# A change to a kernel

A Trainium2 kernel in Tile for eight cores. Each change is traced through the code before it is run; then its result is given, and at the end why.

## The inputs

From the reference program:

~~~python
D_MODEL = 2048
BATCH = 1
SEQ = 256
DEPTH = 1
D_MIX = D_MODEL
HEAD_DIM = 128
ATT_HEADS = (D_MIX // 2) // HEAD_DIM
D_ATT = ATT_HEADS * HEAD_DIM
D_RNN = D_MIX - D_ATT
RNN_BLOCKS = 8
RNN_BLOCK = D_RNN // RNN_BLOCKS
CONV_WIDTH = 4
LRU_C = 8.0
Q_BLOCK = 128
COL_Q = 0
COL_K = COL_Q + D_ATT
COL_V = COL_K + D_ATT
COL_F = COL_V + D_ATT
COL_RX = COL_F + ATT_HEADS
COL_RG = COL_RX + D_RNN
D_IN_PROJ = COL_RG + D_RNN
N_GROUPS = 4
EXPERTS_PER_GROUP = 8
N_EXPERTS = N_GROUPS * EXPERTS_PER_GROUP
TOP_K_INNER = 2
D_EXPERT = D_MODEL // 8
D_PLE = 256
FORGET_BIAS_INIT = 2.0
EPS = 1e-6
kernel_name = "hymba_fox_rglru_hmoe_layer"
~~~

The reference program's inputs, by name, type and shape, before any split over the cores:

~~~text
x: bfloat16 [1, 256, 2048]
p: bfloat16 [1, 1, 256, 256]
mix_norm: bfloat16 [1, 2048]
w_in: bfloat16 [1, 2048, 5128]
b_forget: bfloat16 [1, 8]
q_norm: bfloat16 [1, 128]
k_norm: bfloat16 [1, 128]
conv_w: bfloat16 [1, 4, 1024]
conv_b: bfloat16 [1, 1024]
w_rec_gate: bfloat16 [1, 8, 128, 128]
b_rec_gate: bfloat16 [1, 1024]
w_in_gate: bfloat16 [1, 8, 128, 128]
b_in_gate: bfloat16 [1, 1024]
lru_lambda: bfloat16 [1, 1024]
w_out: bfloat16 [1, 2048, 2048]
ffn_norm: bfloat16 [1, 2048]
w_router_group: bfloat16 [1, 2048, 4]
w_router_expert: bfloat16 [1, 2048, 32]
w_expert_gate: bfloat16 [1, 32, 2048, 256]
w_expert_up: bfloat16 [1, 32, 2048, 256]
w_expert_down: bfloat16 [1, 32, 256, 2048]
ple_norm: bfloat16 [1, 2048]
w_ple_gate: bfloat16 [1, 2048, 2048]
w_ple_up: bfloat16 [1, 256, 2048]
~~~

## The kernel

This version passes the check below. Parts that the changes do not touch are left out, as marked.

~~~python
# ... lines 1 to 7 stand in the diff
F32 = mybir.dt.float32
U32 = mybir.dt.uint32
I32 = mybir.dt.int32
AF = mybir.ActivationFunctionType
OP = mybir.AluOpType
AX = mybir.AxisListType
C8 = ("core_a", "core_b", "hbm")
SL = ("hbm", "core_a", "core_b")
# ... lines 16 to 22 stand in the diff
def input_shard_spec():
    return {
        "x": (None, None, "hbm"),
        "mix_norm": (None, "hbm"),
        "w_in": (None, "hbm", None),
# ... lines 28 to 42 left out
def col_slice(r):
    return (r % 2) * 4 + r // 2
def swap_with_pair(tc, nc, cc, dst, src, sem):
    for arm in tc.SwitchCoreId([mybir.EngineType.Pool], n=128):
        peer = get_hbm_peer(arm.pa)
        cc.remote_dma(dst, src, remote_sem=sem, pid=peer.peer_pid, routing_id=peer.peer_routing_id,
                      dma_engine_mask=peer.peer_dma_mask)
    cc.wait_inc(sem, 16, acquire=[dst])
def kernel(tc, ins, outs):
    nc = tc.nc
    ins = {k: v[tuple(slice(None) for _ in v.shape)] for k, v in ins.items()}
    out = outs[0]
    V, S, G, T = nc.vector, nc.scalar, nc.gpsimd, nc.tensor
    sync_dep = mybir.DependencyInfo(mybir.DependencyClass.Sync, mybir.DependencyReason.DATA)
    pid = nc.sync.partition_id()
    pidV = nc.vector.partition_id()
    pidG = nc.gpsimd.partition_id()
    with tc.sbuf_pool(name="w", bufs=1) as wp, tc.sbuf_pool(name="s", bufs=1) as sp, \
            tc.sbuf_pool(name="r", bufs=2) as rp, tc.psum_pool(name="ps", bufs=1) as pp, \
            tc.manual_schedule():
        def ps(tag, shape, dt=F32, name=None):
            return pp.tile(shape, dt, tag=tag, name=name or ("ps_" + tag))
        def st(shape, dt=F32, name=None, tag=None):
            return sp.tile(shape, dt, name=name, tag=tag or name)
        mrall = wp.tile([128, 8, 256], FH, name="mrall")
        maall = wp.tile([128, 8, 256], FH, name="maall")
# ... lines 69 to 79 stand in the diff
                s_ = next(semi)
                n = cc.remote_dma_broadcast_einops(dst, src, remote_sem=s_, repeat="R p f -> S p R f")
                return cc.wait_inc(s_, n, acquire=[dst])
            big = []
            def wload(o, i, after=None):
# ... lines 85 to 89 left out
                big.append(d)
                return d
            ld = nc.sync.dma_start
            S.preload_act_table_set(LNEXP)
# ... lines 94 to 96 left out
            e0 = wp.tile([128, 4096], BF, name="e0", tag="A0")
            x_sb = e0[:, 0:2048].rearrange("p (t c) -> p t c", t=2)
            e0f = e0[:, 2048:4096].bitcast(F32)
            e2 = wp.tile([128, 2048], F32, name="e2", tag="A2")
# ... lines 101 to 103 left out
            par3 = st([16, 128], BF, "par3")
# ... lines 105 to 109 left out
            wo = wp.tile([128, 16, 256], BF, name="wo", tag="A5")
# ... lines 111 to 113 left out
            gff = st([128, 256], BF, "gff")
            wr16 = st([128, 2, 36], BF, "wr16")
# ... lines 116 to 175 left out
            identf = st([128, 128], F32, "identf")
# ... lines 177 to 179 left out
            identb = st([128, 128], BF, "identb")
# ... lines 181 to 185 left out
            onesf = st([128, 128], F32, "onesf")
            G.memset(onesf[:], 1.0)
            identh = st([128, 128], FH, "identh")
            G.tensor_copy(identh[:], identf[:])
            maskb = st([128, 128], BF, "maskb")
            G.memset(maskb[:], 0.0)
            G.affine_select(out=maskb[:], in_=maskb[:], pattern=[[-1, 128]], compare_op=OP.is_ge,
                            fill=-1e30, base=0, channel_multiplier=1)
            ntri = st([128, 256], FH, "ntri")
            G.memset(ntri[:], -1.0)
            G.affine_select(out=ntri[:], in_=ntri[:], pattern=[[1, 256]], compare_op=OP.is_ge,
                            fill=0.0, base=0, channel_multiplier=-1)
            stri = st([128, 128], BF, "stri")
            G.memset(stri[:], 1.0)
            G.affine_select(out=stri[:], in_=stri[:], pattern=[[1, 128]], compare_op=OP.is_gt,
                            fill=0.0, base=0, channel_multiplier=-1)
            onesb = st([128, 128], BF, "onesb")
            G.memset(onesb[:], 1.0)
            iota32 = st([128, 32], F32, "iota32")
            G.iota(iota32[:], pattern=[[1, 32]], base=0, channel_multiplier=0, allow_small_or_imprecise_dtypes=True)
            iota1 = st([128, CAP], FH, "iota1")
            G.iota(iota1[:], pattern=[[1, CAP]], base=1, channel_multiplier=0, allow_small_or_imprecise_dtypes=True)
            iop1 = st([128, 2], F32, "iop1")
            G.iota(iop1[:], pattern=[[128, 2]], base=1, channel_multiplier=1, allow_small_or_imprecise_dtypes=True)
# ... lines 210 to 216 stand in the diff
            pidS = nc.scalar.partition_id()
            othS = 1 - pidS % 2
            pv_ps = ps("b2", [128, 8], BF, "pv_ps")
            T.transpose(pv_ps[:], par[:], identb[0:8, 0:8])
            gmix = st([128, 8], F32, "gmix")
            V.tensor_copy(gmix[:], pv_ps[:])
            xhl = wp.tile([128, 2, 8, 256], FH, name="xhl", tag="A1")
# ... lines 224 to 227 left out
            sqb = wp.tile([128, 2, 1024], BF, name="sqb", tag="A6")
            sqj = st([128, 256], BF, "sqj")
            sqk = st([128, 128], BF, "sqk")
            rx_ps = ps("b4", [128, 2, 256], F32, "rx_ps")
            rg_ps = ps("b5", [128, 2, 256], F32, "rg_ps")
            xtags = ("b0", "b1", "b6", "b7")
            def tp(j):
                tpx = ps(xtags[j % 4], [128, 256], BF, "tpx")
                for t in range(2):
                    T.transpose(tpx[:, t * 128:(t + 1) * 128], x_sb[:, t, j * 128:(j + 1) * 128], identb[:])
                S.activation(xh[:, j, :], tpx[:], AF.Copy, scale=gmix[:, j:j + 1])
# ... lines 239 to 243 left out
            V.scalar_tensor_tensor(out=sqb[:, 1, :], in0=x_sb[:, 1, :], scalar=1.0, in1=x_sb[:, 1, :], op0=OP.mult, op1=OP.mult,
                                   accum_out=ss[:, 1:2])
            swap_with_pair(tc, nc, cc, rcs[:], ss[:], next(semi))
# ... lines 247 to 261 left out
            pv2_ps = ps("b2", [128, 32], BF, "pv2_ps")
            rb_ps = ps("b0", [128, 256], F32, "rb_ps")
# ... lines 264 to 272 left out
            swap_with_pair(tc, nc, cc, rcr[:], snr[:], next(semi))
            rxs = e2[:, 1296:1555]
            gs = e2[:, 1556:1812]
# ... lines 276 to 296 left out
            qk_p = [ps(("b0", "b2")[t], [128, 512], F32, "qk_p%d" % t) for t in range(2)]
            vf_p = [ps(("b1", "b3")[t], [128, 264], F32, "vf_p%d" % t) for t in range(2)]
            snq = [e2[:, 512 + 392 * t:904 + 392 * t] for t in range(2)]
            def warm(bank, n, cols=256):
                w_ps = ps(bank, [128, cols], F32, "w_ps")
                for _ in range(n):
                    T.matmul(w_ps[:], identh[:], ntri[:, 0:cols], start=True, stop=True)
# ... lines 304 to 312 left out
            def send_qkv(t):
                S.activation(snq[t][:, 0:256].rearrange("p (j h c) -> p j h c", j=2, h=1), qkview(qk_p[t][:], othS), AF.Copy, scale=rstd[:, t:t + 1])
                V.tensor_scalar(out=snq[t][:, 256:384], in0=vf_p[t][:, bass.ds(othV * 128, 128)], scalar1=rstd[:, t:t + 1], scalar2=None, op0=OP.mult)
                sent[t] = V.tensor_scalar(out=snq[t][:, 384:392], in0=vf_p[t][:, 256:264], scalar1=rstd[:, t:t + 1], scalar2=None, op0=OP.mult)
                return swap_with_pair(tc, nc, cc, rcq[t][:], snq[t][:], next(semi))
            for k in range(8):
                mm1(0, k)
            V.tensor_tensor(out=rxs[:, 3:259], in0=rxs[:, 3:259], in1=rcr[:, 0, :], op=OP.add)
            y = st([128, 256], F32, "y", "T0")
            V.tensor_scalar(out=y[:], in0=rxs[:, 3:259], scalar1=pv[:, 4:5], scalar2=pv[:, 5:6], op0=OP.mult, op1=OP.add)
# ... lines 323 to 328 stand in the diff
            T.matmul(gt_ps[:, 0, :], wrg[:], y16[:], start=True, stop=True)
            T.matmul(gt_ps[:, 1, :], wig[:], y16[:], start=True, stop=True)
            send_qkv(0)
            g2 = e0f[:, 512:768]
            g3 = e0f[:, 768:1024]
            th = st([128, 2, 256], F32, "th", "U0")
            av = st([128, 256], F32, "av", "T1")
            t2 = st([128, 256], F32, "t2", "T2")
            S.activation(g2[:], gs[:], AF.Square)
            S.activation(th[:, 0, :], gt_ps[:, 0, :], AF.Tanh, scale=0.5, bias=hb[:, 0:1])
            S.activation(t2[:], th[:, 0, :], AF.Tanh, scale=kh[:, 0:1], bias=kh[:, 0:1])
            S.activation(av[:], th[:, 0, :], AF.Exp, scale=kh[:, 1:2], bias=kh[:, 1:2])
            V.tensor_scalar(out=g3[:], in0=g2[:], scalar1=0.044715, scalar2=1.0, op0=OP.mult, op1=OP.add)
            V.tensor_tensor(out=g3[:], in0=g3[:], in1=gs[:], op=OP.mult)
            S.activation(g3[:], g3[:], AF.Tanh, scale=0.7978845608028654)
            S.activation(th[:, 1, :], gt_ps[:, 1, :], AF.Tanh, scale=0.5, bias=hb[:, 1:2])
            S.preload_act_table_set(LNEXP)
            a2 = st([128, 256], F32, "a2", "T3")
            V.scalar_tensor_tensor(out=a2[:], in0=av[:], scalar=0.25, in1=av[:], op0=OP.mult, op1=OP.mult)
            s2 = st([128, 256], F32, "s2", "T4")
# ... lines 349 to 355 stand in the diff
                mm1(1, k)
            z = st([128, 2], F32, "z")
            zt = st([128, 2], F32, "zt")
            lf = st([128, 2], F32, "lf")
            lfh = st([128, 2, 2, 128], FH, "lfh", "U2")
            ms = st([128, 4], F32, "ms")
            msr = st([128, 4], F32, "msr")
            vt = st([128, 2, 128], FH, "vt")
            qs = [st([128, 2, 128], F32, "qs%d" % t) for t in range(2)]
            qn = [st([128, 2, 128], F32, "qn%d" % t) for t in range(2)]
            kT = st([128, 256], F32, "kT", "U3")
            qT = st([128, 256], F32, "qT", "U4")
            PT = st([128, 3, 128], FH, "PT")
            ma = st([128, 256], FH, "ma")
            bfp = bfg[:, bass.ds(pidV, 1)]
            def recv_qkv(t):
                V.scalar_tensor_tensor(out=qs[t][:].unsqueeze(2), in0=qkview(qk_p[t][:], ownV), scalar=rstd[:, t:t + 1],
                                       in1=rcq[t][:, 0:256].rearrange("p (j h c) -> p j h c", j=2, h=1), op0=OP.mult, op1=OP.add)
                V.scalar_tensor_tensor(out=z[:, t:t + 1], in0=vf_p[t][:, bass.ds(pidV + 256, 1)], scalar=rstd[:, t:t + 1],
                                       in1=rcq[t][:, bass.ds(pidV + 384, 1)], op0=OP.mult, op1=OP.add)
                V.scalar_tensor_tensor(out=sqk[:], in0=qs[t][:, 1, :], scalar=1.0, in1=qs[t][:, 1, :], op0=OP.mult, op1=OP.mult,
                                       accum_out=ms[:, 2 * t + 1:2 * t + 2])
                S.activation(sqj[:, 0:128], qs[t][:, 0, :], AF.Square, accum_out=ms[:, 2 * t:2 * t + 1])
# ... lines 379 to 389 left out
                tq = ps(("b7", "b5")[t], [128, 2, 128], F32, "tq%d" % t)
# ... lines 391 to 412 left out
            ph = [st([128, 128 * (b + 1)], FH, "ph%d" % b) for b in range(2)]
            def soft_max(b, lg):
                V.tensor_reduce(out=nm[b][:], in_=lg[:], axis=AX.X, op=OP.max, negate=True)
                S.activation(pr[b][:], lg[:], AF.Exp, bias=nm[b][:], accum_out=rs[b][:])
            def soft_div(b):
                V.reciprocal(ri[b][:], rs[b][:])
                V.tensor_scalar(out=ph[b][:], in0=pr[b][:], scalar1=ri[b][:], scalar2=None, op0=OP.mult)
                return ph[b]
            def attend(b, ph):
                pt_ps = ps("b6", [128, b + 1, 128], FH, "pt_ps%d" % b)
                for j in range(b + 1):
                    T.transpose(pt_ps[:, j, :], ph[:, j * 128:(j + 1) * 128], identh[:])
                S.copy(PT[:, b, :], pt_ps[:, 0, :])
                if b == 1:
                    V.tensor_copy(PT[:, 2, :], pt_ps[:, 1, :])
                at_ps = ps("b7", [128, 128], F32, "at_ps%d" % b)
                T.matmul(at_ps[:], vt[:, 0, :], PT[:, b, :], start=True, stop=(b == 0))
                if b == 1:
# ... lines 431 to 443 stand in the diff
            norm_qk(0)
# ... lines 445 to 513 stand in the diff
                wd.append(a)
            for pr_ in range(2):
                for ch in range(4):
                    cs = slice(ch * 512, ch * 512 + 512)
                    for g in (2 * pr_, 2 * pr_ + 1):
                        wload(wd[g][:, :, cs], wed[:, bass.ds(pid + 8 * g, 1), :, cs].rearrange("p e k d -> p (e k) d"))
            wpg = wp.tile([128, 16, 256], BF, name="wpg", tag="A4")
# ... lines 521 to 528 stand in the diff
            gix = st([128, 2, 8], U32, "gix")
            gne = st([128, 2, 4], F32, "gne")
            ge = st([128, 2, 4], F32, "ge")
            em = st([128, 2, 32], F32, "em")
            mx = st([128, 2, 8], F32, "mx")
            ix = st([128, 2, 8], U32, "ix")
            O = st([128, 2, 2, 32], F32, "O", "T8")
            sel = st([128, 2, 32], BF, "sel")
            r1t = st([128, 2, 1], F32, "r1t")
            a_ = []
            b_ = []
            for t in range(2):
# ... lines 541 to 547 stand in the diff
                    out=em[:, t, :].rearrange("p (g e) -> p g e", g=4), in0=gne[:, t, :].unsqueeze(2).to_broadcast([128, 4, 8]), scalar=-1e30,
                    in1=L[:, t, 8:40].rearrange("p (g e) -> p g e", g=4), op0=OP.mult, op1=OP.add))
            for t in range(2):
                a_.append(lambda t=t: V.max(mx[:, t, :], em[:, t, :]))
            for t in range(2):
                a_.append(lambda t=t: V.max_index(ix[:, t, :], mx[:, t, :], em[:, t, :]))
            for t in range(2):
                a_.append(lambda t=t: V.tensor_tensor(out=O[:, t], in0=iota32[:].unsqueeze(1).to_broadcast([128, 2, 32]),
                                                      in1=ix[:, t, 0:2].unsqueeze(2).to_broadcast([128, 2, 32]), op=OP.is_equal))
            a_.append(lambda: V.tensor_tensor(out=sel[:], in0=O[:, :, 0, :], in1=O[:, :, 1, :], op=OP.add))
            b_.append(lambda: V.tensor_scalar(out=r1x[:], in0=L[:, :, 40:41], scalar1=EPS, scalar2=None, op0=OP.add))
            b_.append(lambda: V.tensor_scalar(out=r1[:].bitcast(U32), in0=r1x[:].bitcast(U32), scalar1=1, scalar2=None, op0=OP.logical_shift_right))
            b_.append(lambda: V.tensor_scalar(out=r1[:].bitcast(I32), in0=r1[:].bitcast(I32), scalar1=-1.0, scalar2=float(0x5F3759DF), op0=OP.mult, op1=OP.add))
            for _ in range(2):
# ... lines 562 to 576 stand in the diff
            T.matmul(pos_ps[:, 1, :], stri[:], sel[:, 1], start=False, stop=True)
            gsum = st([128, 2], F32, "gsum")
            e21 = st([128, 2], F32, "e21")
            V.tensor_tensor(out=e21[:].unsqueeze(2), in0=mx[:, :, 1:2], in1=mx[:, :, 0:1], op=OP.subtract)
            for t in range(2):
# ... lines 582 to 597 stand in the diff
                gp = ps("b%d" % (jp % 4), [128, 2, 256], F32, "gp")
                for jj in range(2):
                    for t in range(2):
                        T.matmul(gp[:, jj, :], hall[t][:, jp, jj * 128:(jj + 1) * 128], Srs[:, t, :], start=(t == 0), stop=(t == 1))
                if jp % 2 == 0:
                    V.tensor_copy(xg[:, 2 * sj:2 * sj + 2, :], gp[:])
                else:
                    S.copy(xg[:, 2 * sj:2 * sj + 2, :], gp[:])
            den = st([128, 2], F32, "den")
            V.scalar_tensor_tensor(out=den[:], in0=e21[:], scalar=1.0, in1=gsum[:], op0=OP.add, op1=OP.mult)
            w12 = st([128, 2, 2], F32, "w12")
            V.reciprocal(w12[:, :, 0:1], den[:].unsqueeze(2))
            V.tensor_scalar(out=w12[:, :, 0:1], in0=w12[:, :, 0:1], scalar1=0.5, scalar2=None, op0=OP.mult)
            V.tensor_tensor(out=w12[:, :, 1:2], in0=w12[:, :, 0:1], in1=e21[:].unsqueeze(2), op=OP.mult)
            wmy = st([128, 2], F32, "wmy")
            Om = st([128, 2, 2, 4], F32, "Om", "U4")
            for t in range(2):
                V.tensor_tensor(out=Om[:, t].unsqueeze(3), in0=O[:, t].rearrange("p k (g e) -> p k g e", g=4)[:, :, :, bass.ds(pidV, 1)],
                                in1=w12[:, t].unsqueeze(2).to_broadcast([128, 2, 4]).unsqueeze(3), op=OP.mult)
            V.tensor_reduce(out=wmy[:], in_=Om[:], axis=AX.XY, op=OP.add)
# ... lines 618 to 626 stand in the diff
            V.scalar_tensor_tensor(out=pv1[:], in0=pm[:], scalar=CAP + 0.5, in1=sel[:], op0=OP.is_lt, op1=OP.mult)
            pv2 = st([128, 2, 32], F32, "pv2")
            V.tensor_tensor(out=pv2[:], in0=pm[:], in1=goff[:].rearrange("p g e -> p (g e)").unsqueeze(1).to_broadcast([128, 2, 32]), op=OP.add)
            V.tensor_tensor(out=pv2[:], in0=pv2[:], in1=pv1[:], op=OP.mult)
            slot = st([128, 2, 8], F32, "slot")
            V.tensor_reduce(out=slot[:], in_=pv2[:].rearrange("p t (g e) -> p t e g", g=4), axis=AX.X, op=OP.add)
            slh = st([128, 2, 8], FH, "slh")
            V.tensor_copy(slh[:], slot[:])
            hid = []
            wsl = st([128, 256], F32, "wsl", "T2")
            ScT = wp.tile([128, 2, 8, 256], BF, name="ScT", tag="A5")
            def slot_weights():
                ws_ps = ps("b7", [128, 256], F32, "ws_ps")
                for t in range(2):
                    T.matmul(ws_ps[:], wl[:, t, :], S01[:, t, :], start=(t == 0), stop=(t == 1))
                S.copy(wsl[:], ws_ps[:])
            sc16 = mrall
            def select_bcast(r):
                sc_ps = ps("b%d" % (6 + (r // 2) % 2), [128, 2, 256], F32, "sc_ps")
                for rr in range(2):
                    for t in range(2):
                        T.matmul(sc_ps[:, rr, t * 128:(t + 1) * 128], slh[:, t, r + rr:r + rr + 1].to_broadcast([128, 128]), identh[:], start=True, stop=True)
                S.copy(sc16[:, r:r + 2, :], sc_ps[:])
            def select_t(r):
                for hf in range(2):
                    V.tensor_scalar(out=ScT[:, hf, r:r + 2, :], in0=sc16[:, r:r + 2, :], scalar1=iop1[:, hf:hf + 1], scalar2=None, op0=OP.is_equal)
            def gateup(g):
                gs_ = slice(g * CAP, (g + 1) * CAP)
                gu = ps("b%d" % (4 + g % 2), [128, 4, CAP], F32, "gu%d" % g)
                for m in range(4):
                    for k in range(16):
                        T.matmul(gu[:, m, :], wgu[g][:, k, m * 128:(m + 1) * 128], xg[:, k, gs_], start=(k == 0), stop=(k == 15))
# ... lines 659 to 780 stand in the diff
~~~

## The check

Each version is built for the chip and then run in the instruction-level simulator with its race detector on. The run must end, and the outputs must be finite and agree with the reference within bounds. A version can fail by a data race, a semaphore race, a deadlock, NaN or inf, wrong values, a read of memory that it has not written, or a refusal by the build. The simulator fills memory that was never written with NaN and refuses most reads of bytes that still belong to an earlier tile. Tile gives a tile its slot at its first write; tiles of one tag take their slots in the order in which the code first writes them, while other ready work may be reordered; a deadlock over slots is found when the kernel is built.

## Change 1, to the kernel above

~~~diff
--- before.py
+++ after.py
@@ -1,7 +1,7 @@
 import numpy as np
 import concourse.bass as bass
 from concourse import mybir
-from concourse.replica_groups import get_hbm_peer
+from concourse.replica_groups import get_cc_xor_peer_info, get_hbm_peer
 RG = [list(range(8))]
 BF = mybir.dt.bfloat16
 FH = mybir.dt.float16
@@ -16,7 +16,7 @@
 EPS = 1e-6
 MIX_SCALE = 1.0 / 64.0
 CAP = 64
-RW = 42
+RW = 37
 DEPTH = 4
 LNEXP = "natural_log_exp_and_others"
 EXPS = "exp_and_others"
@@ -69,11 +69,12 @@
         rtall = wp.tile([128, 8, 2 * RW], F32, name="rtall")
         hall = [wp.tile([128, 8, 256], BF, name="hall%d" % t) for t in range(2)]
         yall = [wp.tile([128, 8, 256], BF, name="yall%d" % t) for t in range(2)]
-        pall = [wp.tile([128, 8, 258], BF, name="pall%d" % t) for t in range(2)]
+        pall = [wp.tile([128, 8, 256], BF, name="pall%d" % t) for t in range(2)]
+        pss = st([128, 8, 2], F32, "pss")
         rcs = st([128, 2], F32, "rcs")
         rcr = st([128, 2, 256], F32, "rcr")
         rcq = [st([128, 392], F32, "rcq%d" % t) for t in range(2)]
-        bufs = [mrall, maall, rtall, rcs, rcr] + hall + yall + pall + rcq
+        bufs = [mrall, maall, rtall, pss, rcs, rcr] + hall + yall + pall + rcq
         with tc.collective(replica_groups=RG, shared_outs=[b[:] for b in bufs], sems=len(bufs) + 2) as cc:
             semi = iter(cc.sems)
             def gather(dst, src):
@@ -210,7 +211,8 @@
             goff = st([128, 4, 8], F32, "goff")
             G.iota(goff[:], pattern=[[CAP, 4], [0, 8]], base=0, channel_multiplier=0, allow_small_or_imprecise_dtypes=True)
             rt = st([128, 2, RW], F32, "rt")
-            G.memset(rt[:], -1e30)
+            L = st([128, 2, 4 + RW], F32, "L")
+            G.memset(L[:, :, 0:4], -1e30)
             xc = wp.tile([128, 2, 256], BF, name="xc")
             G.tensor_copy(xc[:], x_sb[:, :, bass.ds((pidG // 2) * 256, 256)])
             ownV, othV = pidV % 2, 1 - pidV % 2
@@ -323,6 +325,8 @@
             for j in range(3):
                 V.scalar_tensor_tensor(out=y[:], in0=rxs[:, j:j + 256], scalar=pv[:, 1 + j:2 + j], in1=y[:], op0=OP.mult, op1=OP.add)
             V.tensor_tensor(out=gs[:], in0=gs[:], in1=rcr[:, 1, :], op=OP.add)
+            gsc = st([128, 256], F32, "gsc", "T6")
+            G.tensor_scalar(out=gsc[:], in0=gs[:], scalar1=0.5 * MIX_SCALE, scalar2=None, op0=OP.mult)
             y16 = st([128, 256], FH, "y16")
             S.copy(y16[:], y[:])
             gt_ps = ps("b6", [128, 2, 256], F32, "gt_ps")
@@ -349,7 +353,7 @@
             V.scalar_tensor_tensor(out=s2[:], in0=a2[:], scalar=0.25, in1=t2[:], op0=OP.add, op1=OP.mult)
             S.activation(s2[:], s2[:], AF.Ln, bias=tiny[:])
             S.activation(s2[:], s2[:], AF.Exp, scale=0.5)
-            V.scalar_tensor_tensor(out=g3[:], in0=g3[:], scalar=1.0, in1=gs[:], op0=OP.add, op1=OP.mult)
+            V.scalar_tensor_tensor(out=g3[:], in0=g3[:], scalar=1.0, in1=gsc[:], op0=OP.add, op1=OP.mult)
             iy = st([128, 256], F32, "iy", "T5")
             V.scalar_tensor_tensor(out=iy[:], in0=th[:, 1, :], scalar=1.0, in1=y[:], op0=OP.add, op1=OP.mult)
             for k in range(8):
@@ -431,13 +435,13 @@
                     T.matmul(at_ps[:], vt[:, 1, :], PT[:, 2, :], start=False, stop=True)
                 return V.tensor_scalar(out=ma[:, b * 128:(b + 1) * 128], in0=at_ps[:], scalar1=MIX_SCALE, scalar2=None, op0=OP.mult)
             recv_qkv(0)
-            uu = st([128, 256], F32, "uu", "T6")
+            uu = st([128, 256], F32, "uu", "T7")
             V.tensor_tensor(out=uu[:], in0=s2[:], in1=iy[:], op=OP.mult)
             hs = st([128, 256], F32, "hs", "T8")
             V.tensor_tensor_scan(out=hs[:], data0=av[:], data1=uu[:], initial=0.0, op0=OP.mult, op1=OP.add)
             send_qkv(1)
             mr = st([128, 256], FH, "mr")
-            V.scalar_tensor_tensor(out=mr[:], in0=g3[:], scalar=0.5 * MIX_SCALE, in1=hs[:], op0=OP.mult, op1=OP.mult)
+            G.tensor_tensor(out=mr[:], in0=g3[:], in1=hs[:], op=OP.mult)
             gather(mrall[:], mr[:])
             stream(8, sent[1])
             warm("b6", 8)
@@ -445,69 +449,95 @@
             lg0 = logits(0)
             recv_qkv(1)
             soft_max(0, lg0)
-            pv3_ps = ps("b4", [128, 16], BF, "pv3_ps")
-            T.transpose(pv3_ps[:], par3[:], identb[0:16, 0:16])
+            px_ps = ps("b4", [128, 528], BF, "px_ps")
+            T.transpose(px_ps[:, 512:528], par3[:], identb[0:16, 0:16])
+            for j in range(2):
+                for t in range(2):
+                    T.transpose(px_ps[:, j * 256 + t * 128:j * 256 + (t + 1) * 128], xc[:, t, j * 128:(j + 1) * 128], identb[:])
+            warm("b6", 6)
             norm_qk(1)
+            xcT = st([128, 2, 256], BF, "xcT")
+            S.copy(xcT[:].rearrange("p a b -> p (a b)"), px_ps[:, 0:512])
             ph0 = soft_div(0)
             lg1 = logits(1)
-            soft_max(1, lg1)
-            attend(0, ph0)
-            pv3 = st([128, 16], F32, "pv3")
-            V.tensor_copy(pv3[:], pv3_ps[:])
-            S.preload_act_table_set(EXPS)
-            ph1 = soft_div(1)
-            ho = [ps("b%d" % (2 + t), [128, 256], F32, "ho%d" % t) for t in range(2)]
+            hoT = [ps("b%d" % (2 + j), [128, 256], F32, "hoT%d" % j) for j in range(2)]
             def out_rnn(rr):
                 for r in rr:
-                    for t in range(2):
-                        T.matmul(ho[t][:], mrall[:, r, t * 128:(t + 1) * 128], wo[:, 8 + r, :], start=(r == 0), stop=False)
-            out_rnn(range(4))
-            ma_ready = attend(1, ph1)
+                    for j in range(2):
+                        T.matmul(hoT[j][:], wo[:, 8 + r, j * 128:(j + 1) * 128], mrall[:, r, :], start=(r == 0), stop=False)
+            pt_ps = ps("b6", [128, 2, 128], FH, "pt_ps")
+            T.transpose(pt_ps[:, 0, :], ph0[:], identh[:])
+            soft_max(1, lg1)
+            V.tensor_copy(PT[:, 0, :], pt_ps[:, 0, :])
+            out_rnn(range(1))
+            at0_ps = ps("b7", [128, 128], F32, "at0_ps")
+            T.matmul(at0_ps[:], vt[:, 0, :], PT[:, 0, :], start=True, stop=True)
+            V.tensor_scalar(out=ma[:, 0:128], in0=at0_ps[:], scalar1=MIX_SCALE, scalar2=None, op0=OP.mult)
+            pv3 = st([128, 16], F32, "pv3")
+            S.copy(pv3[:], px_ps[:, 512:528])
+            ph1 = soft_div(1)
+            out_rnn(range(1, 4))
+            pt1_ps = ps("b6", [128, 2, 128], FH, "pt1_ps")
+            for j in range(2):
+                T.transpose(pt1_ps[:, j, :], ph1[:, j * 128:(j + 1) * 128], identh[:])
+            S.copy(PT[:, 1, :], pt1_ps[:, 0, :])
+            V.tensor_copy(PT[:, 2, :], pt1_ps[:, 1, :])
+            out_rnn(range(4, 5))
+            at1_ps = ps("b7", [128, 128], F32, "at1_ps")
+            for j in range(2):
+                T.matmul(at1_ps[:], vt[:, j, :], PT[:, 1 + j, :], start=(j == 0), stop=(j == 1))
+            ma_ready = V.tensor_scalar(out=ma[:, 128:256], in0=at1_ps[:], scalar1=MIX_SCALE, scalar2=None, op0=OP.mult)
+            S.preload_act_table_set(EXPS)
             gather(maall[:], ma[:])
             stream(6, ma_ready)
-            out_rnn(range(4, 8))
+            out_rnn(range(5, 8))
+            wrf = st([128, 2, 36], F32, "wrf")
+            for j in range(2):
+                V.tensor_scalar(out=wrf[:, j, :], in0=wr16[:, j, :], scalar1=pv3[:, 2 + j:3 + j], scalar2=None, op0=OP.mult)
+            warm("b5", 6)
+            hT = st([128, 2, 256], F32, "hT", "U0")
+            hsq = st([128, 2, 256], F32, "hsq", "hsq")
+            h1b = st([128, 2, 256], BF, "h1b", "T4")
+            rl_ps = [ps(("b1", "b0")[t], [128, RW], F32, "rl_ps%d" % t) for t in range(2)]
+            def router(j, t):
+                T.matmul(rl_ps[t][:, 0:36], hT[:, j, t * 128:(t + 1) * 128], wrf[:, j, :], start=(j == 0), stop=(j == 1))
+            for j in range(2):
+                for r in range(8):
+                    T.matmul(hoT[j][:], wo[:, r, j * 128:(j + 1) * 128], maall[:, r, :], start=False, stop=(r == 7))
+                V.scalar_tensor_tensor(out=hT[:, j, :], in0=hoT[j][:], scalar=1.0 / MIX_SCALE, in1=xcT[:, j, :], op0=OP.mult, op1=OP.add)
+                S.activation(hsq[:, j, :], hT[:, j, :], AF.Square, scale=2048.0 ** -0.5)
+            for j in range(2):
+                for t in range(2):
+                    router(j, t)
+            h1_ps = [ps("b%d" % (4 + t), [128, 256], F32, "h1_ps%d" % t) for t in range(2)]
+            for t in range(2):
+                for j in range(2):
+                    T.matmul(rl_ps[t][:, 36:37], hsq[:, j, t * 128:(t + 1) * 128], onesf[:, 0:1], start=(j == 0), stop=(j == 1))
+            S.copy(rt[:, 0, :], rl_ps[0][:])
+            rt_ready = V.tensor_copy(rt[:, 1, :], rl_ps[1][:])
+            gather(rtall[:], rt[:].rearrange("p a b -> p (a b)"))
+            for t in range(2):
+                for j in range(2):
+                    T.transpose(h1_ps[t][:, j * 128:(j + 1) * 128], hT[:, j, t * 128:(t + 1) * 128], identf[:])
+                V.tensor_tensor(out=h1b[:, t, :], in0=h1_ps[t][:], in1=gff[:], op=OP.mult)
+                gather(hall[t][:], h1b[:, t, :])
             pT = st([128, 2, 256], BF, "pT")
-            pT_ps = ps("b6", [128, 2, 256], BF, "pT_ps")
+            pT_ps = ps("b3", [128, 2, 256], BF, "pT_ps")
             for t in range(2):
                 for j in range(2):
                     T.transpose(pT_ps[:, j, t * 128:(t + 1) * 128], p_sb[:, t, j * 128:(j + 1) * 128], identb[:])
             S.copy(pT[:], pT_ps[:])
-            wrf = st([128, 2, 36], F32, "wrf")
-            for j in range(2):
-                V.tensor_scalar(out=wrf[:, j, :], in0=wr16[:, j, :], scalar1=pv3[:, 2 + j:3 + j], scalar2=None, op0=OP.mult)
+            warm("b7", 3)
             pu = st([128, 2, 256], F32, "pu")
-            pu_ps = ps("b4", [128, 2, 256], F32, "pu_ps")
+            pu_ps = ps("b2", [128, 2, 256], F32, "pu_ps")
             for t in range(2):
                 for j in range(2):
                     T.matmul(pu_ps[:, t, :], pT[:, j, t * 128:(t + 1) * 128], wpu[:, j, :], start=(j == 0), stop=(j == 1))
             S.mul(pu[:], pu_ps[:], 0.5)
-            warm("b5", 8)
-            h1 = st([128, 2, 256], F32, "h1")
-            h1b = st([128, 2, 256], BF, "h1b", "T4")
-            hT = st([128, 2, 256], F32, "hT", "U0")
-            rl_ps = ps("b1", [128, 2, 36], F32, "rl_ps")
-            for t in range(2):
-                for r in range(8):
-                    T.matmul(ho[t][:], maall[:, r, t * 128:(t + 1) * 128], wo[:, r, :], start=False, stop=(r == 7))
-                V.scalar_tensor_tensor(out=h1[:, t, :], in0=ho[t][:], scalar=1.0 / MIX_SCALE, in1=xc[:, t, :], op0=OP.mult, op1=OP.add)
-                V.tensor_tensor(out=h1b[:, t, :], in0=h1[:, t, :], in1=gff[:], op=OP.mult)
-                S.activation(sqj[:], h1[:, t, :], AF.Square, scale=2048.0 ** -0.5, accum_out=rt[:, t, 40:41])
-            hT_ps = [ps(("b0", "b7")[t], [128, 2, 128], F32, "hT_ps%d" % t) for t in range(2)]
-            for t in range(2):
-                for j in range(2):
-                    T.transpose(hT_ps[t][:, j, :], h1[:, t, j * 128:(j + 1) * 128], identf[:])
-                if t == 0:
-                    V.tensor_copy(hT[:, t, :], hT_ps[t][:].rearrange("p a b -> p (a b)"))
-                else:
-                    S.copy(hT[:, t, :], hT_ps[t][:].rearrange("p a b -> p (a b)"))
-            for t in range(2):
-                for j in range(2):
-                    T.matmul(rl_ps[:, t, :], hT[:, t, j * 128:(j + 1) * 128], wrf[:, j, :], start=(j == 0), stop=(j == 1))
-            V.tensor_copy(rt[:, :, 0:4], rl_ps[:, :, 0:4])
-            rt_ready = V.tensor_copy(rt[:, :, 8:40], rl_ps[:, :, 4:36])
-            gather(rtall[:], rt[:].rearrange("p a b -> p (a b)"))
-            gather(hall[0][:], h1b[:, 0, :])
-            gather(hall[1][:], h1b[:, 1, :])
+            hTg = st([128, 2, 256], F32, "hTg")
+            for j in range(2):
+                G.tensor_scalar(out=hTg[:, j, :], in0=hT[:, j, :], scalar1=pv3[:, j:j + 1], scalar2=None, op0=OP.mult)
+            warm("b7", 26)
             stream(99, rt_ready)
             for g in range(4):
                 a = wp.tile([128, 2, 2048], BF, name="wd%d" % g, tag="A%d" % g)
@@ -521,8 +551,7 @@
             for kg in range(4):
                 ks = slice(kg * 4, kg * 4 + 4)
                 wload(wpg[:, ks, :], ins["w_ple_gate"][0].rearrange("(k p) c -> p k c", p=128)[:, ks, :])
-            L = st([128, 2, RW], F32, "L")
-            V.tensor_reduce(out=L[:].rearrange("p a b -> p (a b)"), in_=rtall[:].rearrange("p r f -> p f r"), axis=AX.X, op=OP.add)
+            V.tensor_reduce(out=L[:, :, 4:], in_=rtall[:].rearrange("p r (t f) -> p t f r", t=2), axis=AX.X, op=OP.add)
             r1 = st([128, 2, 1], F32, "r1")
             r1x = st([128, 2, 1], F32, "r1x")
             gmx = st([128, 2, 8], F32, "gmx")
@@ -541,7 +570,7 @@
                 a_.append(lambda t=t: V.max(gmx[:, t, :], L[:, t, 0:8]))
             for t in range(2):
                 a_.append(lambda t=t: V.max_index(gix[:, t, :], gmx[:, t, :], L[:, t, 0:8]))
-            a_.append(lambda: V.tensor_tensor(out=gne[:], in0=iota32[:, 0:4].unsqueeze(1).to_broadcast([128, 2, 4]),
+            a_.append(lambda: V.tensor_tensor(out=gne[:], in0=iota32[:, 4:8].unsqueeze(1).to_broadcast([128, 2, 4]),
                                               in1=gix[:, :, 0:1].to_broadcast([128, 2, 4]), op=OP.not_equal))
             for t in range(2):
                 a_.append(lambda t=t: V.scalar_tensor_tensor(
@@ -562,15 +591,12 @@
                 b_.append(lambda: V.tensor_tensor(out=r1t[:], in0=r1[:], in1=r1[:], op=OP.mult))
                 b_.append(lambda: V.scalar_tensor_tensor(out=r1t[:], in0=r1t[:], scalar=-0.5, in1=r1x[:], op0=OP.mult, op1=OP.mult))
                 b_.append(lambda: V.scalar_tensor_tensor(out=r1[:], in0=r1t[:], scalar=1.5, in1=r1[:], op0=OP.add, op1=OP.mult))
-            b_.append(lambda: V.tensor_tensor(out=ge[:], in0=L[:, :, 0:4], in1=gmx[:, :, 0:1].to_broadcast([128, 2, 4]), op=OP.subtract))
+            b_.append(lambda: V.tensor_tensor(out=ge[:], in0=L[:, :, 4:8], in1=gmx[:, :, 0:1].to_broadcast([128, 2, 4]), op=OP.subtract))
             while a_ or b_:
                 if a_:
                     a_.pop(0)()
                 if b_:
                     b_.pop(0)()
-            g_ps = ps("b7", [128, 2], F32, "g_ps")
-            T.matmul(g_ps[:].unsqueeze(2), onesf[:], L[:, :, 40:41], start=True, stop=True)
-            warm("b7", 14)
             pos_ps = ps("b6", [128, 2, 32], F32, "pos_ps")
             T.matmul(pos_ps[:, 0, :], stri[:], sel[:, 0], start=True, stop=True)
             T.matmul(pos_ps[:, 1, :], onesb[:], sel[:, 0], start=True, stop=False)
@@ -582,16 +608,17 @@
                 S.activation(ge[:, t, :], ge[:, t, :], AF.Exp, scale=r1[:, t, :], accum_out=gsum[:, t:t + 1])
             for t in range(2):
                 S.activation(e21[:, t:t + 1], e21[:, t:t + 1], AF.Exp, scale=r1[:, t, :])
-            warm("b7", 4)
+            warm("b7", 10)
             pmo = st([128, 2, 4], F32, "pmo")
             own4 = lambda ap: ap.rearrange("p t (g e) -> p t g e", g=4)[:, :, :, bass.ds(pidV, 1)]
             V.scalar_tensor_tensor(out=pmo[:].unsqueeze(3), in0=own4(pos_ps[:]), scalar=1.0, in1=own4(sel[:]), op0=OP.add, op1=OP.mult)
             S01 = st([128, 2, 4 * CAP], FH, "S01", "T0")
             Srs = st([128, 2, 4 * CAP], FH, "Srs", "T1")
             for t in range(2):
-                for g in range(4):
-                    V.tensor_scalar(out=Srs[:, t, g * CAP:(g + 1) * CAP], in0=iota1[:], scalar1=pmo[:, t, g:g + 1], scalar2=r1[:, t, :],
-                                    op0=OP.is_equal, op1=OP.mult)
+                (V, G)[t].tensor_tensor(out=S01[:, t].rearrange("p (g s) -> p g s", g=4), in0=iota1[:].unsqueeze(1).to_broadcast([128, 4, CAP]),
+                                        in1=pmo[:, t].unsqueeze(2).to_broadcast([128, 4, CAP]), op=OP.is_equal)
+            for t in range(2):
+                V.tensor_scalar(out=Srs[:, t], in0=S01[:, t], scalar1=r1[:, t, :], scalar2=None, op0=OP.mult)
             xg = wp.tile([128, 16, 256], BF, name="xg", tag="A6")
             for jp in range(8):
                 sj = col_slice(jp)
@@ -618,9 +645,6 @@
             wl = st([128, 2, 128], FH, "wl", "U2")
             for t in range(2):
                 V.tensor_scalar(out=wl[:, t, :], in0=onesf[:], scalar1=wmy[:, t:t + 1], scalar2=None, op0=OP.mult)
-            for t in range(2):
-                for g in range(4):
-                    V.tensor_scalar(out=S01[:, t, g * CAP:(g + 1) * CAP], in0=iota1[:], scalar1=pmo[:, t, g:g + 1], scalar2=None, op0=OP.is_equal)
             pm = st([128, 2, 32], FH, "pm")
             V.scalar_tensor_tensor(out=pm[:], in0=pos_ps[:], scalar=1.0, in1=sel[:], op0=OP.add, op1=OP.mult)
             pv1 = st([128, 2, 32], F32, "pv1")
@@ -659,122 +683,109 @@
                 if g == 0:
                     slot_weights()
                 tg = rp.tile([128, 2, CAP], F32, name="tg")
+                uw = rp.tile([128, 2, CAP], F32, name="uw")
                 S.activation(tg[:], gu[:, 0:2, :], AF.Tanh, scale=0.5)
+                V.tensor_tensor(out=uw[:], in0=gu[:, 2:4, :], in1=wsl[:, gs_].unsqueeze(1).to_broadcast([128, 2, CAP]), op=OP.mult)
                 V.scalar_tensor_tensor(out=tg[:], in0=tg[:], scalar=1.0, in1=gu[:, 0:2, :], op0=OP.add, op1=OP.mult)
-                V.tensor_tensor(out=tg[:], in0=tg[:], in1=gu[:, 2:4, :], op=OP.mult)
                 hd = st([128, 2, CAP], BF, "hid%d" % g)
-                V.tensor_tensor(out=hd[:], in0=tg[:], in1=wsl[:, gs_].unsqueeze(1).to_broadcast([128, 2, CAP]), op=OP.mult)
+                V.tensor_tensor(out=hd[:], in0=tg[:], in1=uw[:], op=OP.mult)
                 hid.append(hd)
             yb = [hall[i][:].rearrange("p r f -> p (r f)") for i in range(2)]
             semy = [next(semi), next(semi)]
-            def down(pr_):
-                for ch in range(4):
+            def down(pr_, chs):
+                for ch in chs:
                     dn = ps("b%d" % ch, [128, 512], F32, "dn")
                     for ft in range(2):
                         for q in range(2):
                             g = 2 * pr_ + q
                             T.matmul(dn[q * 64:(q + 1) * 64, :], hid[g][:, ft, :], wd[g][:, ft, ch * 512:(ch + 1) * 512], start=(ft == 0), stop=(ft == 1))
                     s0 = 2 * ((2 * ch) % 4) + (2 * ch) // 4
-                    yo = yb[pr_].rearrange("p (s c) -> p s c", s=8)[:, s0:s0 + 3:2, :]
+                    yo = yb[pr_].rearrange("p (s c) -> p s c", s=8)
                     dv = dn[:].rearrange("p (s c) -> p s c", s=2)
-                    if ch % 2 == 0:
-                        V.tensor_copy(yo, dv)
+                    if ch == 3:
+                        V.tensor_copy(yo[:, s0, :], dv[:, 0, :])
+                        S.copy(yo[:, s0 + 2, :], dv[:, 1, :])
+                    elif ch == 1:
+                        S.copy(yo[:, s0:s0 + 3:2, :], dv)
                     else:
-                        S.copy(yo, dv)
-                n = cc.remote_dma_broadcast_einops(yall[pr_][:], yb[pr_].rearrange("p (s c) -> p s c", s=8), remote_sem=semy[pr_], rearrange="R p S c -> S p R c")
-                cc.wait_inc(semy[pr_], n, acquire=[yall[pr_][:]])
+                        V.tensor_copy(yo[:, s0:s0 + 3:2, :], dv)
+                if chs[-1] == 3:
+                    n = cc.remote_dma_broadcast_einops(yall[pr_][:], yb[pr_].rearrange("p (s c) -> p s c", s=8), remote_sem=semy[pr_], rearrange="R p S c -> S p R c")
+                    cc.wait_inc(semy[pr_], n, acquire=[yall[pr_][:]])
             gateup(0)
             gateup(1)
             select_bcast(0)
             select_bcast(2)
             gateup(2)
-            down(0)
+            down(0, (0, 1))
             select_t(0)
-            select_t(2)
-            gateup(3)
             select_bcast(4)
             select_bcast(6)
-            warm("b6", 4)
-            down(1)
+            gateup(3)
+            select_t(2)
+            down(0, (2, 3))
+            down(1, (0, 1, 2, 3))
             select_t(4)
             select_t(6)
-            mo = [ps("b%d" % (6 + t), [128, 256], F32, "mo%d" % t) for t in range(2)]
-            def combine(pr_, t):
+            moT = [ps("b%d" % (6 + j), [128, 256], F32, "moT%d" % j) for j in range(2)]
+            def combine(pr_, j):
                 for r in range(8):
-                    T.matmul(mo[t][:], ScT[:, pr_, r, t * 128:(t + 1) * 128], yall[pr_][:, r, :], start=(pr_ == 0 and r == 0), stop=(pr_ == 1 and r == 7))
+                    T.matmul(moT[j][:], yall[pr_][:, r, j * 128:(j + 1) * 128], ScT[:, pr_, r, :], start=(pr_ == 0 and r == 0), stop=(pr_ == 1 and r == 7))
             combine(0, 0)
             combine(0, 1)
-            h2 = st([128, 2, 256], F32, "h2", "U1")
-            h1f = h1
-            pays = []
-            for t in range(2):
-                combine(1, t)
-            for t in range(2):
-                V.tensor_tensor(out=h2[:, t, :], in0=mo[t][:], in1=h1f[:, t, :], op=OP.add)
-                ss2 = st([128, 1], F32, "ss2_%d" % t)
-                S.activation(sqj[:], h2[:, t, :], AF.Square, scale=2048.0 ** -0.5, accum_out=ss2[:])
-                h2T_ps = ps("b%d" % t, [128, 2, 128], F32, "h2T_ps%d" % t)
+            h2T = st([128, 2, 256], F32, "h2T", "U1")
+            h2sq = st([128, 2, 256], F32, "h2sq", "hsq")
+            for j in range(2):
+                combine(1, j)
+            for j in range(2):
+                pay = st([128, 256], BF, "pay%d" % j, "T%d" % (4 + j))
+                V.scalar_tensor_tensor(out=pay[:], in0=moT[j][:], scalar=pv3[:, j:j + 1], in1=hTg[:, j, :], op0=OP.mult, op1=OP.add)
+                gather(pall[j][:], pay[:])
+                V.tensor_tensor(out=h2T[:, j, :], in0=moT[j][:], in1=hT[:, j, :], op=OP.add)
+                S.activation(h2sq[:, j, :], h2T[:, j, :], AF.Square, scale=2048.0 ** -0.5)
+            ss_ps = ps("b2", [128, 2], F32, "ss_ps")
+            for t in range(2):
                 for j in range(2):
-                    T.transpose(h2T_ps[:, j, :], h2[:, t, j * 128:(j + 1) * 128], identf[:])
-                pay = st([128, 258], BF, "pay%d" % t, "T%d" % (5 + t))
-                V.tensor_scalar(out=pay[:, 0:128], in0=h2T_ps[:, 0, :], scalar1=pv3[:, 0:1], scalar2=None, op0=OP.mult)
-                S.activation(pay[:, 128:256], h2T_ps[:, 1, :], AF.Copy, scale=pv3[:, 1:2])
-                V.tensor_copy(pay[:, 256:257], ss2[:])
-                V.tensor_tensor(out=pay[:, 257:258], in0=ss2[:], in1=pay[:, 256:257], op=OP.subtract)
-                gather(pall[t][:], pay[:])
-            warm("b2", 12)
-            fo = st([128, 2, 256], BF, "fo", "T3")
-            pgs, s3s = [], []
-            for t in range(2):
-                pg = ps("b%d" % (4 + t), [128, 256], F32, "pg%d" % t)
-                for k in range(16):
-                    T.matmul(pg[:], pall[t][:, k // 2, (k % 2) * 128:(k % 2) * 128 + 128], wpg[:, 2 * col_slice(k // 2) + k % 2, :], start=(k == 0), stop=(k == 15))
-                pgs.append(pg)
-                s3s.append(st([128, 1], F32, "s3%d" % t))
-            def rsq(t):
-                s3x = st([128, 1], F32, "s3x%d" % t)
-                s3, s3t = s3s[t], st([128, 1], F32, "s3t%d" % t)
-                V.tensor_reduce(out=s3x[:], in_=pall[t][:, :, 256:258], axis=AX.XY, op=OP.add)
-                yield
-                V.tensor_scalar(out=s3x[:], in0=s3x[:], scalar1=EPS, scalar2=None, op0=OP.add)
-                yield
-                V.tensor_scalar(out=s3[:].bitcast(U32), in0=s3x[:].bitcast(U32), scalar1=1, scalar2=None, op0=OP.logical_shift_right)
-                yield
-                V.tensor_scalar(out=s3[:].bitcast(I32), in0=s3[:].bitcast(I32), scalar1=-1.0, scalar2=float(0x5F3759DF), op0=OP.mult, op1=OP.add)
-                yield
-                for it in range(2):
-                    V.tensor_tensor(out=s3t[:], in0=s3[:], in1=s3[:], op=OP.mult)
-                    yield
-                    V.scalar_tensor_tensor(out=s3t[:], in0=s3t[:], scalar=-0.5, in1=s3x[:], op0=OP.mult, op1=OP.mult)
-                    yield
-                    V.scalar_tensor_tensor(out=s3[:], in0=s3t[:], scalar=1.5, in1=s3[:], op0=OP.add, op1=OP.mult)
-                    yield
-                V.tensor_scalar(out=s3[:], in0=s3[:], scalar1=0.5, scalar2=None, op0=OP.mult)
-                yield
-            def final(t):
-                tt = st([128, 256], F32, "tt%d" % t, "qs%d" % t)
-                S.activation(tt[:], pgs[t][:], AF.Tanh, scale=s3s[t][:])
-                V.scalar_tensor_tensor(out=tt[:], in0=tt[:], scalar=1.0, in1=pu[:, t, :], op0=OP.add, op1=OP.mult)
-                yield
-                V.tensor_tensor(out=fo[:, t, :], in0=tt[:], in1=h2[:, t, :], op=OP.add)
-                yield
-            def send_out(t):
-                fl = (mrall, maall)[t][:].bitcast(BF)
-                gather(fl, fo[:, t, :])
+                    T.matmul(ss_ps[:, t:t + 1], h2sq[:, j, t * 128:(t + 1) * 128], onesf[:, 0:1], start=(j == 0), stop=(j == 1))
+            ss2 = st([128, 2], F32, "ss2")
+            V.tensor_scalar(out=ss2[:], in0=ss_ps[:], scalar1=EPS / 8, scalar2=None, op0=OP.add)
+            gather(pss[:], ss2[:])
+            h2_ps = ps("b0", [128, 2, 256], F32, "h2_ps")
+            for t in range(2):
+                for j in range(2):
+                    T.transpose(h2_ps[:, t, j * 128:(j + 1) * 128], h2T[:, j, t * 128:(t + 1) * 128], identf[:])
+            warm("b3", 9)
+            pgs = [ps("b%d" % (4 + t), [128, 256], F32, "pg%d" % t) for t in range(2)]
+            for j in range(2):
+                for t in range(2):
+                    for r in range(8):
+                        T.matmul(pgs[t][:], pall[j][:, r, t * 128:(t + 1) * 128], wpg[:, 2 * col_slice(r) + j, :], start=(j == 0 and r == 0), stop=(j == 1 and r == 7))
+            s3x = st([128, 2], F32, "s3x")
+            s3t = st([128, 2], F32, "s3t")
+            s3 = st([128, 2], F32, "s3")
+            V.tensor_reduce(out=s3x[:], in_=pss[:].rearrange("p r t -> p t r"), axis=AX.X, op=OP.add)
+            V.tensor_scalar(out=s3[:].bitcast(U32), in0=s3x[:].bitcast(U32), scalar1=1, scalar2=None, op0=OP.logical_shift_right)
+            V.tensor_scalar(out=s3[:].bitcast(I32), in0=s3[:].bitcast(I32), scalar1=-1.0, scalar2=float(0x5F3759DF), op0=OP.mult, op1=OP.add)
+            for it in range(2):
+                V.tensor_tensor(out=s3t[:], in0=s3[:], in1=s3[:], op=OP.mult)
+                V.scalar_tensor_tensor(out=s3t[:], in0=s3t[:], scalar=(-0.5, -0.25)[it], in1=s3x[:], op0=OP.mult, op1=OP.mult)
+                V.scalar_tensor_tensor(out=s3[:], in0=s3t[:], scalar=(1.5, 0.75)[it], in1=s3[:], op0=OP.add, op1=OP.mult)
+            fin = [b_[:].bitcast(BF) for b_ in (mrall, maall)]
+            tts = [st([128, 256], F32, "tt%d" % t, "qs%d" % t) for t in range(2)]
+            for t in range(2):
+                S.activation(tts[t][:], pgs[t][:], AF.Tanh, scale=s3[:, t:t + 1])
+                V.scalar_tensor_tensor(out=tts[t][:], in0=tts[t][:], scalar=1.0, in1=pu[:, t, :], op0=OP.add, op1=OP.mult)
+                V.tensor_tensor(out=fin[t][:, 0, :], in0=tts[t][:], in1=h2_ps[:, t, :], op=OP.add)
+                s_ = next(semi)
+                for arm in tc.SwitchCoreId([mybir.EngineType.Pool], n=128):
+                    rank = arm.logical % 8
+                    if rank:
+                        to = get_cc_xor_peer_info(arm.logical, rank)
+                        cc.remote_dma(fin[t][:, rank, :], fin[t][:, 0, :], remote_sem=s_, pid=to.peer_pid, routing_id=to.peer_routing_id,
+                                      dma_engine_mask=to.peer_dma_mask)
+                    else:
+                        n = sum(bin(get_cc_xor_peer_info(arm.logical + r, r).peer_dma_mask).count("1") for r in range(1, 8))
+                        cc.wait_inc(s_, n, acquire=[fin[t]])
                 for hh in range(2):
-                    nc.sync.dma_start(out=out[0, t * 128:(t + 1) * 128, hh * 1024:hh * 1024 + 1024].rearrange("p (i c) -> p i c", i=4),
-                                      in_=fl.rearrange("p (i h) c -> p h i c", h=2)[:, hh])
-            def steps(it, n):
-                for _ in range(n):
-                    next(it, None)
-            r0_, r1_ = rsq(0), rsq(1)
-            steps(r0_, 99)
-            steps(r1_, 5)
-            f0_ = final(0)
-            steps(f0_, 1)
-            steps(r1_, 1)
-            steps(f0_, 9)
-            send_out(0)
-            steps(r1_, 99)
-            steps(final(1), 9)
-            send_out(1)
+                    (nc.sync, nc.scalar)[hh].dma_start(out=out[0, t * 128:(t + 1) * 128, hh * 1024:hh * 1024 + 1024].rearrange("p (i c) -> p i c", i=4),
+                                                       in_=fin[t].rearrange("p (i h) c -> p h i c", h=2)[:, hh])
~~~

### Trace

1. The hunks, in order.
- Imports gain `get_cc_xor_peer_info`; `RW` 42 to 37.
- `pall` tiles shrink to [128, 8, 256]; new `pss`; `bufs` gains it, so `sems=len(bufs) + 2` changes.
- `rt` loses its memset; `L` is made early, [128, 2, 41], with columns 0:4 filled.
- `gsc` (tag T6) on Pool, read by the `g3` line.
- `uu` moves to T7; `mr` moves to Pool.
- Attention, output projection and router are rewritten, the projection in transposed form: `px_ps` b4, `hoT` b2/b3, `pt_ps` b6, at tiles b7, `rl_ps` b1/b0, `h1_ps` b4/b5, `pT_ps` b3, `pu_ps` b2, `hT` U0, `hsq`, `hTg`.
- `L` reduction and group indices; `g_ps` removed.
- `S01` by broadcast compare, half on Pool; `Srs` from it; the old `S01` loop removed.
- `gateup` gains `uw`; `down` takes chunks; combine is transposed into `moT` b6/b7.
- The tail has new `pay`, `ss_ps`, `h2_ps`, norm and a send to one core.

2. Semaphores: the old list has 13 buffers, so 15 semaphores: four swaps, five gathers, two `semy`, two `pall`, two `fl`. Now there are 14 buffers and 16 semaphores: four swaps, five gathers, two `semy`, two `pall`, one `pss`, two final. The iterator ends exactly, and no semaphore is shared by two transfers.

3. Router layout. `rl_ps[t]` columns 0:36 are logits and 36 the square sum. Both copies write all 37 columns of `rt`, so the lost memset leaves no hole. The reduction writes `L[:, :, 4:]`, 37 of 41 columns: groups at 4:8, experts at 8:40, square sum at 40. The readers `L[:, t, 8:40]` and `L[:, :, 40:41]` agree. `V.max` over 0:8 sees four -1e30 values, then the groups, so `gix` is 4 to 7; `iota32[:, 4:8]` holds 4 to 7, and `ge` reads 4:8. The indices close.

4. RNN gate: `gsc` is gs times 0.5*MIX_SCALE, computed after gs receives `rcr[:, 1, :]`. Then g3 = (g3+1)*gsc and `mr` = g3*hs, the old product. The Pool operands are all SBUF. T6 now serves `gsc` alone. Whether T7 has another user lies in left-out lines.

5. Could `px_ps` lose data? It is 528*2 = 1056 bytes in one bank. The transposes start at byte 1024 and at multiples of 256, with even counts; the Trainium skill's PSUM page says 2-byte transposes land correctly when each pair is an aligned word, and that they overwrite. `xcT` and `pv3` are copied before `h1_ps[0]` takes b4.

6. `hoT` accumulation. r=0 starts each of b2 and b3; ranges 1:4, 4:5, 5:8 and then the eight `maall` passes continue, and r=7 of the last stops. Each bank holds only its own group. The shapes are lhsT [128, 128], rhs [128, 256], out [128, 256] as dims by tokens. The add with `xcT` has one PSUM input. The bank used inside `logits` is left out; `pt_ps` in b6 now comes before `soft_max(1)` instead of after it. Were lg1 in b6, `pt_ps` would have to wait for `soft_max(1)`; no printed line puts it there.

7. `rl_ps` banks: the 36-column groups run j outer, t inner, in different banks. Only after both finish does the column-36 group start. The PSUM page says that this clears bits over the bank, not data; the first group is complete, so nothing is lost. `pu_ps` and `ss_ps` also open their second group after the first has ended.

8. Banks after that: `h1_ps` b4/b5 follow `px_ps` and the warm tile. `pT_ps` b3 and `pu_ps` b2 follow V's reads of `hoT`. Those reads need only earlier work, so no cycle forms. `pos_ps` stays in b6 until `pm`, ahead of `select_bcast(0)`; warm uses b7.

9. Tags: `hT` keeps U0 until the `h2T` add, and no later printed tile takes U0. `h1b` and `pay0` share T4, with the gather of `h1b` long before. `hsq` is read by the square-sum matmuls into `rl_ps` before `h2sq` takes the slot. `h2T` uses U1, as `h2` did. Growth is a few KiB against the removed `h1`, `fo` and `pay` tail; the total cannot be formed.

10. `S01`: position s of group g is `iota1[s] == pmo[t, g]`. iota1 starts at 1, so unselected zeros never match. Times r1 it gives the old `Srs`. The t=1 half runs on Pool from SBUF only, and its consumer on V is a tracked dependency. The Trainium skill names tensor_tensor on GpSimd but does not list its compare operations.

11. Expert part: `wsl` is written in `slot_weights()` before the first `uw`. tg*(gu*wsl) is the old product regrouped. In `down`, ch 0, 1, 2, 3 give s0 = 0, 4, 1, 5; ch 3 splits into slots 5 and 7, matching the stride-2 pair. Broadcasts occur only when `chs[-1] == 3`: once per pair. `select_bcast(4)` takes b6 after the copy of (0); all copies precede `moT`.

12. Combine and tail: `moT[j]` = yall slice (lhsT) by `ScT` [slots, 256 tokens], 16 passes in its own bank. `pay` = moT*pv3 + hTg is (mo+h)*gain, with hTg from Pool. wpg index `2 * col_slice(r) + j` equals the old one for k=2r+j. EPS/8 summed over eight cores is EPS. The second Newton pass with -0.25 and 0.75 folds in the half. `h2_ps` is exactly 2 KiB, filled by transposes, and the last add has one PSUM input.

13. Final send. Ranks 1 to 7 send `fin[t][:, 0, :]` to xor peer rank^rank = 0, slot `rank`. Rank 0 sums the seven senders' mask bits and waits with `acquire=[fin[t]]`. Can a remote write land on rank 0 while `mrall` is still read? Rank 0's last reads are in `select_t`; then come combine and `pay`, whose gather every sender has waited for. `maall` was last read earlier still. Both are ordered.

14. Can the tail hang? Senders wait for nothing at this stage. Rank 0's ACT queue may hold the t=0 output DMA ahead of the t=1 Tanh, but the senders need nothing further from rank 0. No cycle.

15. Ranks 1 to 7 also store `fin[t]` to `out`, with own data in slot 0 and old `sc16` or `maall` contents in slots 1 to 7. Those bytes were written and are finite as bf16 bit patterns of small fp16 values, so they are neither NaN nor unwritten. Are these outputs compared? Every core already stored the whole of `out` before, so the copies were replicas. Which replica is checked the printed lines do not say; were all compared, the result would be wrong values. Rank 0's copy is complete: slot (i h) maps to column h*4+i, which is `col_slice`.

16. Weighing. No certain fault follows from the printed lines. The open points are, in order, the partial outputs on ranks 1 to 7, the compare on Pool, and the unseen bank of lg1. The riskiest new access is the remote write into `fin[t]` on rank 0, closed by `cc.wait_inc(s_, n, acquire=[fin[t]])` and by the earlier `pall` gathers. The forecast is a pass.

Verdict before the run: it passes the check (chance of passing: 72 in 100).

### Result

The version was refused by the build.

~~~text
AssertionError: tensor_tensor on nc.gpsimd: is_equal with in0 dt.float16, in1 dt.float32 and out dt.float16 has no Pool-engine datapath: with a floating-point out the Pool engine runs only pow, or add, subtract and mult on floating-point inputs (neuron-cc: NCC_IBIR766 "the Pool engine only supports pow/add/subtract/mult for float TensorTensor", or NCC_IXCG966 / NCC_IXCG083 when in0 is a 32- or 64-bit integer); use nc.vector.tensor_tensor
~~~

## Trying a fix

Step 10 named this access and left it open. The message's `is_equal` with in0 float16 (`iota1`), in1 float32 (`pmo`) and out float16 (`S01`) is the t=1 half that `(V, G)[t]` sends to Pool. The repair puts that comparison on the Vector engine; the other new Pool operations only multiply.

~~~diff
--- before.py
+++ after.py
@@ -616,6 +616,6 @@
             Srs = st([128, 2, 4 * CAP], FH, "Srs", "T1")
             for t in range(2):
-                (V, G)[t].tensor_tensor(out=S01[:, t].rearrange("p (g s) -> p g s", g=4), in0=iota1[:].unsqueeze(1).to_broadcast([128, 4, CAP]),
-                                        in1=pmo[:, t].unsqueeze(2).to_broadcast([128, 4, CAP]), op=OP.is_equal)
+                V.tensor_tensor(out=S01[:, t].rearrange("p (g s) -> p g s", g=4), in0=iota1[:].unsqueeze(1).to_broadcast([128, 4, CAP]),
+                                in1=pmo[:, t].unsqueeze(2).to_broadcast([128, 4, CAP]), op=OP.is_equal)
             for t in range(2):
                 V.tensor_scalar(out=Srs[:, t], in0=S01[:, t], scalar1=r1[:, t, :], scalar2=None, op0=OP.mult)
~~~

Both halves of `S01` now use the Vector form that the message recommends, with the same values, tile and readers. No buffer, semaphore or bank changes. The build stopped at this line, so everything after it is still untested: the send of `fin[t]` to one core, the partial outputs on ranks 1 to 7, and the new tail. Those risks outweigh any from the patch, but the printed lines show no certain second fault, so a pass is more likely. Chance of passing: 76 in 100.

The patched version was refused by the build.

~~~text
ValueError: Not enough space for pool "s" with 50.59375 kb per partition, max_allocated=0 in MemoryType.SB. There was 48.40625 kb per partition left
Pool allocated at kernel.py:60
~~~

### A second try, on top of the first

The first fault is gone: the build passes the comparison and stops at one that it hid. Pool `s` needs 50.59375 KiB and 48.40625 remain, so 2.1875 are missing. Step 9 left this total open. Change 1 adds `hsq` and `hTg`, 2 KiB each, `xcT`, 1 KiB, and moves `uu` to T7, likely one more; removing `h1` returns 2. Pool `r` opens after `s`, and its two buffers of `tg` and of `uw` take 2 KiB, so likely over 4 KiB must go. `gsc` is last read before `uu` is written, so both fit T6. T3 lost `fo`. `hsq`, split by j, fits T3 and T6, and `hTg` follows it there after the square-sum matmuls. `h2sq` can take U0 once both `h2T` additions have read `hT`. That frees 5 KiB without changing a value.

~~~diff
--- before.py
+++ after.py
@@ -436,5 +436,5 @@
                 return V.tensor_scalar(out=ma[:, b * 128:(b + 1) * 128], in0=at_ps[:], scalar1=MIX_SCALE, scalar2=None, op0=OP.mult)
             recv_qkv(0)
-            uu = st([128, 256], F32, "uu", "T7")
+            uu = st([128, 256], F32, "uu", "T6")
             V.tensor_tensor(out=uu[:], in0=s2[:], in1=iy[:], op=OP.mult)
             hs = st([128, 256], F32, "hs", "T8")
@@ -497,5 +497,5 @@
             warm("b5", 6)
             hT = st([128, 2, 256], F32, "hT", "U0")
-            hsq = st([128, 2, 256], F32, "hsq", "hsq")
+            hsq = [st([128, 256], F32, "hsq%d" % j, ("T3", "T6")[j]) for j in range(2)]
             h1b = st([128, 2, 256], BF, "h1b", "T4")
             rl_ps = [ps(("b1", "b0")[t], [128, RW], F32, "rl_ps%d" % t) for t in range(2)]
@@ -506,5 +506,5 @@
                     T.matmul(hoT[j][:], wo[:, r, j * 128:(j + 1) * 128], maall[:, r, :], start=False, stop=(r == 7))
                 V.scalar_tensor_tensor(out=hT[:, j, :], in0=hoT[j][:], scalar=1.0 / MIX_SCALE, in1=xcT[:, j, :], op0=OP.mult, op1=OP.add)
-                S.activation(hsq[:, j, :], hT[:, j, :], AF.Square, scale=2048.0 ** -0.5)
+                S.activation(hsq[j][:], hT[:, j, :], AF.Square, scale=2048.0 ** -0.5)
             for j in range(2):
                 for t in range(2):
@@ -513,5 +513,5 @@
             for t in range(2):
                 for j in range(2):
-                    T.matmul(rl_ps[t][:, 36:37], hsq[:, j, t * 128:(t + 1) * 128], onesf[:, 0:1], start=(j == 0), stop=(j == 1))
+                    T.matmul(rl_ps[t][:, 36:37], hsq[j][:, t * 128:(t + 1) * 128], onesf[:, 0:1], start=(j == 0), stop=(j == 1))
             S.copy(rt[:, 0, :], rl_ps[0][:])
             rt_ready = V.tensor_copy(rt[:, 1, :], rl_ps[1][:])
@@ -535,7 +535,7 @@
                     T.matmul(pu_ps[:, t, :], pT[:, j, t * 128:(t + 1) * 128], wpu[:, j, :], start=(j == 0), stop=(j == 1))
             S.mul(pu[:], pu_ps[:], 0.5)
-            hTg = st([128, 2, 256], F32, "hTg")
-            for j in range(2):
-                G.tensor_scalar(out=hTg[:, j, :], in0=hT[:, j, :], scalar1=pv3[:, j:j + 1], scalar2=None, op0=OP.mult)
+            hTg = [st([128, 256], F32, "hTg%d" % j, ("T3", "T6")[j]) for j in range(2)]
+            for j in range(2):
+                G.tensor_scalar(out=hTg[j][:], in0=hT[:, j, :], scalar1=pv3[:, j:j + 1], scalar2=None, op0=OP.mult)
             warm("b7", 26)
             stream(99, rt_ready)
@@ -735,12 +735,13 @@
             combine(0, 1)
             h2T = st([128, 2, 256], F32, "h2T", "U1")
-            h2sq = st([128, 2, 256], F32, "h2sq", "hsq")
             for j in range(2):
                 combine(1, j)
             for j in range(2):
                 pay = st([128, 256], BF, "pay%d" % j, "T%d" % (4 + j))
-                V.scalar_tensor_tensor(out=pay[:], in0=moT[j][:], scalar=pv3[:, j:j + 1], in1=hTg[:, j, :], op0=OP.mult, op1=OP.add)
+                V.scalar_tensor_tensor(out=pay[:], in0=moT[j][:], scalar=pv3[:, j:j + 1], in1=hTg[j][:], op0=OP.mult, op1=OP.add)
                 gather(pall[j][:], pay[:])
                 V.tensor_tensor(out=h2T[:, j, :], in0=moT[j][:], in1=hT[:, j, :], op=OP.add)
+            h2sq = st([128, 2, 256], F32, "h2sq", "U0")
+            for j in range(2):
                 S.activation(h2sq[:, j, :], h2T[:, j, :], AF.Square, scale=2048.0 ** -0.5)
             ss_ps = ps("b2", [128, 2], F32, "ss_ps")
~~~

Pool `s` should fall to about 45.6 KiB, leaving about 2.8 for pool `r`, which needs at least 2. Each reused slot is released by earlier work in code order, so no slot cycle should form. If T7 has an unseen user, 1 KiB of the saving is lost and pool `r` may not fit. The run on eight cores is still untested, with its partial outputs on ranks 1 to 7. Chance of passing: 72 in 100.

The patched version passed the check.

The pass shows that the pools now fit and that no further fault lay behind the two; the patched version was not run on a chip. The patch cures both and gives up the split of `S01` over two engines. `h2sq` now waits for both `h2T` additions. The 5 KiB freed and the 45.6 KiB left guess at unseen users of T7. "Only multiply" is false: `G.memset(L[:, :, 0:4], -1e30)` is also new on Pool.

## Why change 1 failed

Two rules decide. By the first message, `tensor_tensor` on Pool with a floating-point output runs pow, or add, subtract and mult on floating-point inputs. Before the change, Vector's `tensor_scalar` made these masks.

For space, tiles of one tag share slots sized to the largest, and each tag not yet in use adds its own bytes to the pool. Before the change, `h1` held one such slot where `hsq` and `hTg` now took two, and `uu` shared T6.

On a chip. The build refuses this version, so no program exists and nothing reaches a chip.

The trace in hindsight. Step 10 found the line and saw that "The t=1 half runs on Pool from SBUF only", but it did not settle whether Pool can run that compare. Step 16 kept the compare as an open point beneath a forecast of a pass. The printed code gave a hint: every other printed compare through `tensor_tensor`, such as those for `O` and `gne`, is issued on `V`, and Pool's printed compares appear only in `affine_select`. Step 4 has the same gap: it passed `G.tensor_tensor` for `mr` on memory alone, although `mult` on floats is legal there.

Step 9 noted the growth and said that "the total cannot be formed", yet step 16 left space out of its open points. The total is hidden, but most of the difference can be counted from the printed tiles: 4 KiB for `hsq` and `hTg` and 1 KiB for `xcT`, against 2 KiB for `h1`. T7 adds 1 KiB more if no left-out tile uses it. `fo` and `pay` had shared slots, so removing them freed little.

The other doubts of step 16 can be settled as far as the check goes: the patched version passed with the partial outputs on ranks 1 to 7 and with the bank of lg1 unchanged.

To carry over. When a change moves a `tensor_tensor` to `nc.gpsimd`, check its operation and dtypes as well as its memory: by the message, with a floating-point output Pool takes only pow, or add, subtract and mult on floating-point inputs, so a compare such as `is_equal` is refused. When a change adds tiles, count the slots it adds and removes tag by tag: a removed tile that shared a tag may free nothing.
